# A change to a kernel

A Trainium2 kernel in raw Bass. Each change is traced through the code before it is run; then its result is given, and at the end why.

## The inputs

From the reference program:

~~~python
D_MODEL = 2048
BATCH = 1
SEQ = 256
DEPTH = 1
CONV_CH = 1024
CONV_K = 31
N_HEADS = 8
QK_NOPE = 128
QK_ROPE = 64
V_HEAD = 128
QK_HEAD = QK_NOPE + QK_ROPE
Q_LORA = 768
KV_LORA = 512
ATTN_CH = N_HEADS * V_HEAD
MIX_WIDTH = CONV_CH + ATTN_CH
IN_COLS = 2 * CONV_CH + Q_LORA + KV_LORA + QK_ROPE
ROPE_THETA = 10000.0
Q_BLOCK = 128
D_FF = ((8 * D_MODEL // 3 + 255) // 256) * 256
EPS = 1e-6
POOL_WIDTH = D_MODEL // 2
POOL_WINDOWS = (2, 4, 8, 16)
POOL_GROUP = POOL_WIDTH // len(POOL_WINDOWS)
LRU_WIDTH = D_MODEL // 2
LRU_HEADS = 8
LRU_HEAD_DIM = LRU_WIDTH // LRU_HEADS
CONV_WIDTH = 4
LRU_C = 8.0
MIX_WIDTH_2 = POOL_WIDTH + LRU_WIDTH
IN_PROJ_WIDTH = POOL_WIDTH + 2 * LRU_WIDTH
PEER_HEADS = 8
PEER_N_KEYS = 128
PEER_N_EXPERTS = PEER_N_KEYS * PEER_N_KEYS
PEER_D_KEY = 256
PEER_HALF = PEER_D_KEY // 2
PEER_TOPK = 16
PEER_CHUNK = 128
_drawn_inputs = setup_inputs
def setup_inputs(seed=0):
    out = dict(first_inputs(seed))
    for name, value in second_inputs(seed + 1).items():
        if name != "x":
            out[name + "_2"] = value
    return out
def setup_inputs(seed=0):
    import zlib
    import numpy as np
    out = dict(_drawn_inputs(seed))
    spreads = {}
    factors = {'conv_ln_b': 3.154,
     'norm1_g_2': 3.928,
     'pool_b_2': 7.617,
     'pool_scale_2': 18.987,
     'conv_b_2': 12.506,
     'gate_a_b_2': 64.0,
     'gate_x_b_2': 50.406,
     'norm2_g_2': 30.272,
     'norm_f_g_2': 7.851}
    for name, (base, spread) in spreads.items():
        noise = np.random.default_rng([zlib.crc32(name.encode()), seed]).standard_normal(out[name].shape)
        drawn = base * np.exp(spread * noise) if base else spread * noise
        out[name] = __import__('jax').numpy.asarray(drawn.astype(out[name].dtype))
    for name, factor in factors.items():
        out[name] = (out[name] * factor).astype(out[name].dtype)
    return out
~~~

## The kernel

This version passes the check below. Parts that the changes do not touch are left out, as marked.

~~~python
from contextlib import ExitStack
import numpy as np
import concourse.bass as bass
from concourse import mybir
ALU = mybir.AluOpType
ACT = mybir.ActivationFunctionType
AX = mybir.AxisListType
F32 = mybir.dt.float32
F32R = mybir.dt.float32r
I32 = mybir.dt.int32
U32 = mybir.dt.uint32
P = 128
S = 256
TT = S // P
D = 2048
DT = D // P
# ... lines 17 to 26 left out
EPS = 1e-6
# ... lines 28 to 34 left out
PH = 8
NKEY = 128
TOPK = 16
HSLOTS = TT * TOPK
SLOTS = PH * HSLOTS
# ... lines 40 to 65 stand in the diff
UNIT = 2048
KU = 8
CG = 256
HCH = 16
CHUNKS = [(c, min(HCH, FT - c)) for c in range(0, FT, HCH)]
def unit_plan():
    seq = [("in1", 26, True), ("kraw", 1, False), ("uq", HEADS, False), ("ukv", HEADS // 2, False), ("out1", 16, True)]
# ... lines 73 to 79 stand in the diff
        unit[name], piece[name], plain[name] = len(free), n_piece, n_plain
        for _ in range(n):
            loads.append({"kraw": 2, "uq": 4}.get(name, 1) + (loads[-RING] if len(loads) >= RING else 0))
# ... lines 83 to 89 left out
UNIT0, PIECE0, PLAIN0, FREE, LOADS = unit_plan()
# ... lines 91 to 105 left out
def param_columns():
    at, col = {}, 0
    for tile in PARAM_TILES:
        for name, rows in tile:
# ... lines 110 to 112 left out
def build(nc, A, out):
    PC, NPARAM = param_columns()
    n_param_dmas = sum(len(t) for t in PARAM_TILES)
    with ExitStack() as ctx:
        def sem(name):
            return ctx.enter_context(nc.semaphore(name))
        base = -(-nc.sbuf_base // 64) * 64
        place = {}
        at = base
# ... lines 122 to 125 left out
        def sb(name, region, start, shape, dt=F32):
            return nc.alloc_sbuf_tensor_at(name, shape, dt, offset=place[region] + 4 * start)
        raw = sb("raw", "raw", 0, [P, RING, UNIT])
        whi = sb("whi", "whi", 0, [P, 4, KU, P], F32R)
        wlo = sb("wlo", "wlo", 0, [P, 4, KU, P], F32R)
        xhi = sb("xhi", "xhi", 0, [P, DT, S], F32R)
        xlo = sb("xlo", "xlo", 0, [P, DT, S], F32R)
        res = sb("res", "res", 0, [P, DT, S])
        tmp = sb("tmp", "tmp", 0, [P, DT, S])
        mix = sb("mix", "mix", 0, [P, DT, S])
        r_at = [0]
        def keep(name, shape, dt=F32):
            n = int(np.prod(shape[1:]))
            t = sb(name, "rest", r_at[0], shape, dt)
# ... lines 140 to 143 left out
        ident = keep("ident", [P, P])
# ... lines 145 to 151 left out
        small = keep("small", [P, 64])
        x_stat = keep("x_stat", [P, 6])
        halfpi = keep("halfpi", [P, 1])
        iota16 = keep("iota16", [P, TOPK])
# ... lines 156 to 161 stand in the diff
        prow = sb("prow", "tmp", 0, [P, len(PARAM_TILES), P])
        xin = sb("xin", "mix", 0, [P, TT, D])
        xn = sb("xn", "arena", 0, [P, TT, D])
        xsq = sb("xsq", "xlo", 0, [P, TT, D])
# ... lines 166 to 190 left out
        win = sb("win", "arena", 8344, [P, WMAX + S])
        win2 = sb("win2", "arena", 8616, [P, WMAX + S])
        edge = sb("edge", "arena", 8888, [P, len(POOL_WINDOWS), WMAX])
        p_d = tmp[:, 0:8, :]
# ... lines 195 to 208 stand in the diff
        cand = sb("cand", "spare", 256, [P, TOPK * TOPK])
        cand2 = sb("cand2", "spare", 512, [P, TOPK * TOPK])
        top_v = sb("top_v", "spare", 768, [P, 2, TOPK])
# ... lines 212 to 215 left out
        cposi = sb("cposi", "spare", 896, [P, 2, TOPK], I32)
        cposf = sb("cposf", "spare", 928, [P, 2, TOPK])
        pl_all = ctx.enter_context(nc.psum_tensor("pl", [P, 2048], F32))
# ... lines 219 to 225 stand in the diff
        pos_in = sem("pos_in")
        slot_full = [sem(f"slot_full{n}") for n in range(RING)]
        w_hi = sem("w_hi")
        w_lo = sem("w_lo")
        piece_used = sem("piece_used")
        plain_used = sem("plain_used")
# ... lines 232 to 271 left out
        o_done = sem("o_done")
        o_ready = sem("o_ready")
        gate_scaled = sem("gate_scaled")
# ... lines 275 to 282 stand in the diff
        out1_ready = sem("out1_ready")
        res1_ready = sem("res1_ready")
        silu_ready = sem("silu_ready")
# ... lines 286 to 304 left out
        out2_ready = sem("out2_ready")
        tok_T = sem("tok_T")
        tok_r = sem("tok_r")
        key_T = sem("key_T")
        key_ready = sem("key_ready")
        wq_ready = sem("wq_ready")
        sc_done = sem("sc_done")
        sc_ready = sem("sc_ready")
        sel_max = sem("sel_max")
        sel_exp = sem("sel_exp")
        sel_ready = sem("sel_ready")
# ... lines 316 to 322 stand in the diff
        fin_sq = sem("fin_sq")
        fin_inv = sem("fin_inv")
        fin_rstd = sem("fin_rstd")
        fin_out = sem("fin_out")
        stored = sem("stored")
        dve_step = sem("dve_step")
        const_step = sem("const_step")
        def landed(unit):
            return 16 * LOADS[unit]
# ... lines 332 to 335 left out
        def two_tiles(a, g, i=None):
            return a[:, 2 * g:2 * g + 2, :] if i is None else a[:, bass.ds(i * 4 + 2 * g, 2), :]
# ... lines 338 to 341 left out
        def plain(unit, *shape):
            n = int(np.prod(shape))
            v = raw[:, unit % RING, 0:n]
            if len(shape) == 2:
                return v.rearrange("p (a b) -> p a b", a=shape[0])
            return v.rearrange("p (a b c) -> p a b c", a=shape[0], b=shape[1])
        IN1_COLS = [c for j in range(4) for c in (j * CG, CONV_CH + j * CG)] + [2 * CONV_CH + j * CG for j in range(5)]
        IN2_COLS = [CONV_CH + j * CG for j in range(4)] + [j * CG for j in range(4)] + [2 * CONV_CH + j * CG for j in range(4)]
        def in2_unit(g):
            name, first = ("in2a", 0) if g < 8 else ("in2b", 8) if g < 11 else ("in2c", 11)
# ... lines 352 to 354 left out
        def _(sp):
            for t in range(TT):
                sp.dma_start(xin[:, t, :], A["x"][0, t * P:(t + 1) * P, :]).then_inc(x_in[t], 16)
            def slot_free(unit, i=None, step=0):
                if unit < RING:
                    return
                split, count = FREE[unit - RING]
# ... lines 362 to 371 left out
            def group(unit, w, cols):
                for half in range(2):
                    slot_free(unit + half)
                    split_unit(unit + half, block_of(w, half * KU, KU, cols))
            def groups(unit, n, parts, halves_first=False):
                for m in range(4):
                    j, half = (m % 2, m // 2) if halves_first else (m // 2, m % 2)
                    w, cols, step, k0, k = parts[j]
                    slot_free(unit + m)
                    split_unit(unit + m, block_of(w, k0 + half * k, k, cols), k)
                with sp.Fori(1, n) as i:
                    for j, (w, cols, step, k0, k) in enumerate(parts):
                        for half in range(2):
                            u = unit + 2 * j + half
                            slot_free(u + RING, i, 8)
                            src = w[0, (k0 + half * k) * P:(k0 + (half + 1) * k) * P, bass.ds(i * step + cols, CG)]
                            split_unit(u, src.rearrange("(k p) c -> p k c", p=P), k)
# ... lines 389 to 413 left out
            for m in range(HEADS):
# ... lines 415 to 417 left out
                for a in range(2):
                    for at, c, m in ((a * NOPE, 0, NOPE), (2 * NOPE + a * ROPE, NOPE, ROPE)):
                        src = block_of(A["w_uq"], half * QLT // 2, QLT // 2, (2 * n + a) * QK + c, m)
                        sp.dma_start(w[:, :, at:at + m], src).then_inc(slot_full[u % RING], 16)
            for n in range(HEADS // 2):
# ... lines 423 to 425 left out
                sp.dma_start(plain(u, KVT, c), block_of(A["w_ukv"], 0, KVT, n * c, c)).then_inc(slot_full[u % RING], 16)
# ... lines 427 to 436 left out
            for n, w in enumerate(("gate_a_w_2", "gate_x_w_2")):
                u = UNIT0["gates"] + n
                slot_free(u)
                sp.dma_start(plain(u, 8, P), A[w][0].rearrange("h p c -> p h c")).then_inc(slot_full[u % RING], 16)
            for n in range(8, 12):
                if n == 11:
                    u = UNIT0["pool"]
                    slot_free(u)
# ... lines 445 to 466 stand in the diff
            def link(ins):
                steps[0] += 1
                ins.then_inc(const_step, 1)
                pool.wait_ge(const_step, steps[0])
# ... lines 471 to 495 left out
            for m, name in enumerate(WIDE):
# ... lines 497 to 502 left out
                nc.gpsimd.tensor_tensor(sq_sum[:], a, b, ALU.add).then_inc(sq_added, 1)
                pool.wait_ge(sq_added, 7 * m + 1)
                with pool.Fori(1, 4) as i:
                    for j in range(2):
                        pool.wait_ge(norm_sq, i * 2 + (n + j + 1))
                        pool.sem_inc(pool_step, 1)
                        a = sq_r[:, j] if sq is None else two_tiles(sq, j, i)
                        nc.gpsimd.tensor_tensor(sq_sum[:], sq_sum[:], a, ALU.add).then_inc(sq_added, 1)
                        pool.wait_ge(sq_added, i * 2 + (7 * m + j))
                        pool.sem_inc(pool_step, 1)
                if name in POOL_LO:
                    u, n = UNIT0[POOL_LO[name]], PIECE0[POOL_LO[name]]
                    for q in range(4):
                        w = raw[:, (u + q // 2) % RING, 0:KU * CG].rearrange("p (k f c) -> p k f c", k=KU, f=2)
                        pool.wait_ge(w_hi, n + q + 1)
# ... lines 518 to 532 stand in the diff
                    .then_inc(row_full[b], 16)
        @block.tensor
        def _(pe):
            mm = nc.tensor.matmul
# ... lines 537 to 542 left out
            for n in range(8):
# ... lines 544 to 547 left out
                x_tiles(xin, t, f4, pg[n % 3]).then_inc(x_T, 1)
            pe.wait_ge(par_in, 16 * n_param_dmas)
            for t, tile in enumerate(PARAM_TILES):
                rows = sum(r for _, r in tile)
# ... lines 552 to 569 left out
            def wide_total(name):
                n = NI[name]
                pe.wait_ge(norm_inv, n)
                pe.wait_ge(sq_added, 7 * (WIDE.index(name) + 1))
                mm(pnorm, ones[:], sq_sum[:, 0, :], start=True, stop=False)
                mm(pnorm, ones[:], sq_sum[:, 1, :], start=False, stop=True).then_inc(norm_sum, 1)
            def half_group(first, half, banks, xh=xhi, xl=xlo, k=KU, i=None, step=0, arriving=None):
# ... lines 577 to 590 left out
            def group(piece, banks, rest=None, **k):
                half_group(piece, 0, banks, **k)
                if rest:
                    pe.wait_ge(*rest)
                half_group(piece + 2, 1, banks, **k)
            PAIRS = (pl[0:2], pl[2:4])
# ... lines 597 to 602 left out
            def layer(piece, turns, ready, done=0, first=0, **k):
                with pe.Fori(first, turns) as i:
                    for j in range(2):
                        pe.wait_ge(ready, i * 2 + (done + j + 1))
                        group(piece + 4 * j, PAIRS[j], i=i, step=8, **k)
# ... lines 608 to 682 left out
            for hd in range(HEADS):
# ... lines 684 to 697 left out
                mm(pg[1 + hd % 2][:, P:S], v_tok[:, 1, v], probT[:, b + S:b + S + P], start=False, stop=True,
                   skip_group_check=True).then_inc(o_done, 1)
# ... lines 700 to 746 left out
            pe.sem_inc(plain_used, 2)
# ... lines 748 to 751 left out
            pe.wait_ge(slot_full[u % RING], landed(u))
# ... lines 753 to 762 left out
                last.then_inc(pool_done, 1)
            pe.wait_ge(pool_done, 4)
# ... lines 765 to 805 stand in the diff
                    pe.wait_ge(sc_ready, 2 * (n - 1))
                for m in range(4):
                    t, half = m // 2, m % 2
# ... lines 809 to 816 stand in the diff
            last.then_inc(rstd_T, 1)
            pe.wait_ge(norm_inv, NI["n2"] + 1)
            for m in range(8):
# ... lines 820 to 822 left out
                elif m == 5:
                    pe.wait_ge(sc_ready, 2)
                elif m >= 6:
                    pe.wait_ge(tok_r, m - 1)
                bank = pg[f4] if t == 0 else pl[3 - m % 2]
# ... lines 828 to 831 left out
            queries(1)
            pe.wait_ge(tok_r, 8)
            peer_scores(1)
# ... lines 835 to 840 stand in the diff
            def copy(o, i):
                return nc.scalar.activation(o, i, ACT.Copy)
            def four(bank):
                return bank[:].rearrange("p (a b) -> p a b", a=4)
            def two(bank):
                return bank[:].rearrange("p (a b) -> p a b", a=2)
            def norm_squares(n, src, sq):
                tiles = NORMS[n][1]
                for t in range(0, tiles, 4):
                    e = min(t + 4, tiles)
                    activation(sq[:, t:e, :], src[:, t:e, :], ACT.Square).then_inc(norm_sq, 1)
            def norm_root(n):
# ... lines 853 to 855 left out
                activation(rstd[:], invms[:], ACT.Sqrt).then_inc(norm_rstd, 1)
            def weights_hi(unit, piece, k=KU, i=None, step=0, halves=(0, 1)):
                for half in halves:
                    u = unit + half
                    act.wait_ge(slot_full[u % RING], landed(u) if i is None else i * (2 * step) + landed(u))
                    w = raw[:, u % RING, 0:k * CG].rearrange("p (k f c) -> p k f c", k=k, f=2)
                    for f in range(2):
                        n = piece + 2 * half + f
                        if n >= 4:
                            act.wait_ge(piece_used, n - 3 if i is None else i * step + (n - 3))
                        copy(whi[:, n % 4, 0:k, :], w[:, :, f, :]).then_inc(w_hi, 1)
# ... lines 867 to 907 left out
            PAIRS = (pl[0:2], pl[2:4])
# ... lines 909 to 952 left out
            def exponentials(hd):
# ... lines 954 to 958 left out
                activation(prob[:, b:b + P], score[:, b:b + P], ACT.Exp, bias=small[:, m:m + 1],
                           accum_out=small[:, m + 2:m + 3]).then_inc(exp_ready, 1)
                activation(prob[:, b + P:b + 3 * P], score[:, b + P:b + 3 * P], ACT.Exp, bias=small[:, m + 1:m + 2],
                           accum_out=small[:, m + 3:m + 4]).then_inc(exp_ready, 1)
# ... lines 963 to 991 left out
            def layer(name, turns, ready, dst, sq):
# ... lines 993 to 1067 left out
            for hd in range(8):
# ... lines 1069 to 1071 left out
                activation(l_r[:, hd, :], pg[hd % 3][:, 0:S], ACT.Sigmoid, bias=col("gate_a_b_2", hd)).then_inc(gates_ready, 1)
                activation(l_i[:, hd, :], pg[hd % 3][:, S:2 * S], ACT.Sigmoid, bias=col("gate_x_b_2", hd)).then_inc(gates_ready, 1)
# ... lines 1074 to 1077 left out
            for hd in range(8):
                activation(l_m[:, hd, :], l_r[:, hd, :], ACT.Tanh, scale=small[:, 16 + hd:17 + hd]).then_inc(decay, 1)
            act.wait_ge(decay, 8)
            for hd in range(8):
                activation(l_r[:, hd, :], l_r[:, hd, :], ACT.Exp, scale=small[:, 8 + hd:9 + hd]).then_inc(decay, 1)
            in2_hi(10)
            gelu(9)
            for hd in range(8):
                act.wait_ge(mult_arg, hd + 1)
                activation(l_m[:, hd, :], l_m[:, hd, :], ACT.Sqrt).then_inc(mult_ready, 1)
# ... lines 1088 to 1090 left out
            act.wait_ge(piece_used, PIECE0["out2"])
            for t in range(0, DT, 4):
                act.wait_ge(*((pool_y, t + 4) if t < 8 else (lru_y, t - 4)))
                copy(xhi[:, t:t + 4, :], mix[:, t:t + 4, :]).then_inc(x_hi, 1)
# ... lines 1095 to 1123 stand in the diff
                bank = four(pl[2 + n % 2])
                for t in range(TT):
                    copy(sc[t][:, n], bank[:, 2 * t:2 * t + 2]).then_inc(sc_ready, 1)
            def gate_exp(t, n):
                act.wait_ge(sel_max, t * PH + n + 1)
                at = t * HROWS + n * TOPK
# ... lines 1130 to 1140 stand in the diff
            for m in range(8):
                act.wait_ge(tok_T, m + 1)
# ... lines 1143 to 1167 stand in the diff
            steps = [0]
            def link(ins):
                steps[0] += 1
                ins.then_inc(dve_step, 1)
                dve.wait_ge(dve_step, steps[0])
            def norm_inverse(n, d):
# ... lines 1174 to 1177 left out
                V.reciprocal(invms[:], meansq[:]).then_inc(norm_inv, 1)
# ... lines 1179 to 1186 left out
            def weights_lo(unit, piece, k=KU, i=None, step=0, between=None, halves=(0, 1)):
                for half in halves:
                    u = unit + half
                    w = raw[:, u % RING, 0:k * CG].rearrange("p (k f c) -> p k f c", k=k, f=2)
                    for f in range(2):
                        n = piece + 2 * half + f
                        dve.wait_ge(w_hi, n + 1 if i is None else i * step + (n + 1))
                        V.tensor_tensor(wlo[:, n % 4, 0:k, :], w[:, :, f, :], whi[:, n % 4, 0:k, :].bitcast(F32), ALU.subtract)\
                            .then_inc(w_lo, 1)
                        if between:
                            between()
# ... lines 1198 to 1331 left out
            def layer(name, turns):
                u, n = UNIT0[name], PIECE0[name]
                weights_lo(u + 2, n + 4)
                with dve.Fori(1, turns) as i:
                    weights_lo(u, n, i=i, step=8)
                    weights_lo(u + 2, n + 4, i=i, step=8)
# ... lines 1338 to 1506 left out
            for g in range(4):
                dve.wait_ge(pool_done, g + 1)
                for f in range(2):
                    t = 2 * g + f
                    V.tensor_scalar(mix[:, t, :], pg[g % 3][:, f * S:(f + 1) * S], col("pool_b_2", t), col("pool_scale_2", t),
                                    ALU.add, ALU.mult).then_inc(pool_y, 1)
# ... lines 1513 to 1516 left out
            for q in range(2):
                input_lo("out2", mix, (4 * q,))
                for hd in range(4 * q, 4 * q + 4):
                    if hd % 2 == 0:
                        dve.wait_ge(gelu_ready, hd // 2 + 1)
                    V.tensor_tensor(mix[:, 8 + hd, :], l_xc[:, hd, :], l_gelu[:, hd, :], ALU.mult).then_inc(lru_y, 1)
# ... lines 1523 to 1525 left out
            dve.wait_ge(x_lo, 4 * (SPLITS["out2"] + 1))
            def out2_out(g, i=None):
                dve.wait_ge(piece_used, pc + 4 * (g + 1) if i is None else i * 8 + (pc + 4 * (g + 1)))
# ... lines 1529 to 1532 left out
                last.then_inc(out2_ready, 1)
                dve.wait_ge(out2_ready, 2 + g + 1 if i is None else i * 2 + (2 + g + 1))
                t = gain2 + 2 * g
# ... lines 1536 to 1558 stand in the diff
            def best(sets):
                for s, rest, v, ix in sets:
                    last = V.max(v[:, 0:8], s)
# ... lines 1562 to 1572 left out
            def best_keys(t, n):
                dve.wait_ge(sc_ready, 2 * n + t + 1)
                best([(sc[t][:, n, m, :], work[:, m, :], top_v[:, m, :], top_i[:, m, :]) for m in range(2)])
                V.tensor_copy(top_f[:], top_i[:])
                link(V.tensor_tensor(cand[:].rearrange("p (a b) -> p a b", a=TOPK),
                                     wide(top_v[:, 0, :], 2, [P, TOPK, TOPK]),
                                     wide(top_v[:, 1, :], 1, [P, TOPK, TOPK]), ALU.add))
            def choose(t, n):
# ... lines 1581 to 1584 left out
                at = t * HROWS + n * TOPK
# ... lines 1586 to 1597 left out
                for half in range(2):
                    last = V.tensor_reduce(cposf[:, half, :], picks[half], AX.X, ALU.add)
                link(last)
                V.scalar_tensor_tensor(expert[:, at:at + TOPK], cposf[:, 0, :], float(NKEY), cposf[:, 1, :],
# ... lines 1602 to 1624 stand in the diff
                    last = V.tensor_tensor(qh[:, n % 2, half, :], pl[n % 2][:, half * S:(half + 1) * S], rstd[:], ALU.mult)
                last.then_inc(wq_ready, 1)
            def row_weights(t, half):
                first = t * HROWS + half * 4 * TOPK
                s4 = small[:, 8 * half:8 * half + 4]
                g3 = gate[:, first:first + 4 * TOPK].rearrange("p (s k) -> p s k", k=TOPK)
                dve.wait_ge(sel_exp, t * PH + half * 4 + 4)
                link(V.tensor_reduce(s4, g3, AX.X, ALU.add))
                link(V.reciprocal(s4, s4))
# ... lines 1634 to 1701 stand in the diff
        'conv_b_2', 'gate_a_w_2', 'gate_a_b_2', 'gate_x_w_2', 'gate_x_b_2', 'lru_lambda_2', 'w_out_2', 'norm2_g_2',
        'peer_wq_2', 'peer_keys1_2', 'peer_keys2_2', 'peer_u_2', 'peer_v_2', 'norm_f_g_2']
def kernel(**inputs):
# ... lines 1705 to 1716 left out
~~~

## The check

Each version is built for the chip and then run in the instruction-level simulator with its race detector on. The run must end, and the outputs must be finite and agree with the reference within bounds. A version can fail by a data race, a semaphore race, a deadlock, NaN or inf, wrong values, a read of memory that it has not written, or a refusal by the build. The simulator fills memory that was never written with NaN and refuses most reads of bytes that still belong to an earlier tile.

## Change 1, to the kernel above

~~~diff
--- before.py
+++ after.py
@@ -40,26 +40,36 @@
 NEG = -3.0e38
 HROWS = PH * TOPK
 def row_order():
-    order = [("u", 0, n, k) for n in range(PH) for k in range(TOPK)]
-    for n in range(PH):
-        for k in range(TOPK):
-            order += [("u", 1, n, k), ("v", 0, n, k)]
-    return order + [("v", 1, n, k) for n in range(PH) for k in range(TOPK)]
+    def rows(table, t, heads):
+        return [(table, t, n, k) for n in heads for k in range(TOPK)]
+    low, high = range(PH // 2), range(PH // 2, PH)
+    order = rows("u", 0, low)
+    for u, v in ((rows("u", 0, high), rows("v", 0, low)), (rows("u", 1, low), rows("v", 0, high)),
+                 (rows("u", 1, high), rows("v", 1, low))):
+        for pair in zip(u, v):
+            order += pair
+    return order + rows("v", 1, high)
+def row_user(table, t, n, k):
+    if table == "u":
+        return "dot"
+    return "sum" if t == 1 and n >= PH // 2 and k % 2 == 0 else "add"
 ROW_ORDER = row_order()
 ROW_AT = {what: j for j, what in enumerate(ROW_ORDER)}
-ROWS_FIRST = 4
-ROWS_ALL = 15
+ROWS_FIRST = 11
+ROWS_ALL = 17
 ROWS_GROW = 64
 def row_buffers():
-    before, uses, plan = {}, {}, []
+    before, uses, count, plan = {}, {}, {}, []
     ring = list(range(ROWS_FIRST))
-    for j in range(len(ROW_ORDER)):
+    for j, what in enumerate(ROW_ORDER):
         if j == ROWS_GROW:
             ring = list(range(ROWS_FIRST, ROWS_ALL)) + ring[j % ROWS_FIRST:] + ring[:j % ROWS_FIRST]
         b = ring[j % ROWS_FIRST if j < ROWS_GROW else (j - ROWS_GROW) % ROWS_ALL]
         uses[b] = uses.get(b, 0) + 1
-        plan.append((b, uses[b], before.get(b, 0)))
-        before[b] = j + 1
+        user = row_user(*what)
+        count[user] = count.get(user, 0) + 1
+        plan.append((b, uses[b], count[user], before.get(b)))
+        before[b] = (user, count[user])
     return plan
 ROW_PLAN = row_buffers()
 RING = 4
@@ -73,7 +83,7 @@
     for j, (_, n) in enumerate(CHUNKS):
         seq += [(f"gu{j}", 2 * n, True), (f"down{j}", 16, True)]
     seq += [("in2a", 16, True), ("gates", 2, False), ("in2b", 6, True), ("pool", 1, False), ("in2c", 2, True),
-            ("out2", 16, True), ("keys", 2, False), ("wq", 16, True)]
+            ("keys", 2, False), ("out2", 16, True), ("wq", 16, False)]
     unit, piece, plain, free, loads = {}, {}, {}, [], []
     n_piece = n_plain = 0
     for name, n, split in seq:
@@ -156,6 +166,7 @@
         gate = keep("gate", [P, SLOTS])
         expert = keep("expert", [P, SLOTS], I32)
         dots = keep("dots", [P, SLOTS])
+        sq_sum_at = r_at[0]
         sq_sum = keep("sq_sum", [P, 2, S])
         sq_r = keep("sq_r", [P, 2, 2, S])
         CPAD = CONV_K - 1
@@ -195,14 +206,13 @@
         l_m = tmp[:, 8:16, :]
         l_r = mix[:, 8:16, :]
         acc = sb("acc", "arena", 0, [P, TT, D])
-        keysT = sb("keysT", "arena", TT * D, [P, 2 * PH, NKEY])
+        keysT = sb("keysT", "tmp", 0, [P, 2 * PH, NKEY])
         gain_d = sb("gain_d", "arena", TT * D + 2 * PH * NKEY, [P, D])
-        zhi = sb("zhi", "tmp", 0, [P, DT, S], F32R)
-        zlo = sb("zlo", "mix", 0, [P, DT, S], F32R)
-        homes = [("xlo", 0), ("xlo", D), ("res", 0), ("res", D)]
-        homes += [("raw", n * UNIT) for n in range(1, RING)]
-        homes += [(region, n * D) for region in ("whi", "wlo", "tmp", "mix") for n in range(2)]
+        homes = [("xlo", 0), ("xlo", D), ("whi", 0), ("whi", D), ("wlo", 0), ("wlo", D), ("tmp", D),
+                 ("arena", 2 * D), ("arena", 4 * D), ("res", 0), ("res", D)]
+        homes += [("raw", n * UNIT) for n in range(RING)] + [("mix", 0), ("mix", D)]
         row = [sb(f"row{n}", region, start, [P, D]) for n, (region, start) in enumerate(homes)]
+        diag = sb("diag", "rest", sq_sum_at, [P, 4, P])
         qh = sq_r
         sc = [sb(f"sc{t}", "xhi", t * 2 * PH * NKEY, [P, PH, 2, NKEY]) for t in range(TT)]
         work = sb("work", "spare", 0, [P, 2, NKEY])
@@ -219,7 +229,7 @@
         pg_all = ctx.enter_context(nc.psum_tensor("pg", [P, 2048], F32))
         pl = [pl_all[:, n * 512:(n + 1) * 512] for n in range(4)]
         pg = [pg_all[:, n * 512:(n + 1) * 512] for n in range(4)]
-        z_at = (sb("z0", "arena", 10240 - D, [P, D]), sb("z1", "raw", 0, [P, D]))
+        z_tok = pg_all
         pnorm = pg[3][:, 0:S]
         x_in = [sem(f"x_in{t}") for t in range(TT)]
         par_in = sem("par_in")
@@ -275,8 +285,6 @@
         silu_scaled = sem("silu_scaled")
         gelu_ready = sem("gelu_ready")
         z_scaled = sem("z_scaled")
-        z_hi = sem("z_hi")
-        z_lo = sem("z_lo")
         zgain_in = sem("zgain_in")
         rstd_T = sem("rstd_T")
         rstd_tok = sem("rstd_tok")
@@ -316,7 +324,13 @@
         gain_in = sem("gain_in")
         pool_step = sem("pool_step")
         row_full = [sem(f"row_full{n}") for n in range(ROWS_ALL)]
-        row_used = sem("row_used")
+        dot_done = sem("dot_done")
+        row_added = sem("row_added")
+        row_summed = sem("row_summed")
+        diag_ready = sem("diag_ready")
+        last_added = sem("last_added")
+        y_ready = sem("y_ready")
+        used_by = {"dot": dot_done, "add": row_added, "sum": row_summed}
         act_ready = sem("act_ready")
         weight_ready = sem("weight_ready")
         z_ready = sem("z_ready")
@@ -445,22 +459,23 @@
                     sp.dma_start(plain(u, 4, 2, 2 * P), A["pool_w_2"][0].rearrange("g (k p) c -> p g k c", p=P))\
                         .then_inc(slot_full[u % RING], 16)
                 group(in2_unit(n), A["w_in_2"], IN2_COLS[n])
-            groups(UNIT0["out2"], 4, [(A["w_out_2"], j * CG, 2 * CG, 0, KU) for j in range(2)])
             for n, w in enumerate(("peer_keys1_2", "peer_keys2_2")):
                 u = UNIT0["keys"] + n
                 slot_free(u)
                 sp.dma_start(plain(u, PH, P), A[w][0].rearrange("h p c -> p h c")).then_inc(slot_full[u % RING], 16)
+            groups(UNIT0["out2"], 4, [(A["w_out_2"], j * CG, 2 * CG, 0, KU) for j in range(2)])
             sp.wait_ge(lru_y, 8)
             sp.dma_start(gain_d[:], A["norm2_g_2"].broadcast_to([P, D])).then_inc(zgain_in, 16)
-            groups(UNIT0["wq"], 4, [(A["peer_wq_2"], j * CG, 2 * CG, 0, KU) for j in range(2)])
+            for n in range(PH):
+                group(UNIT0["wq"] + 2 * n, A["peer_wq_2"], n * CG)
             sp.wait_ge(z_ready, TT)
             sp.dma_start(gain_d[:], A["norm_f_g_2"].rearrange("(a n) -> a n", a=1).broadcast_to([P, D])).then_inc(gain_in, 16)
             for t in range(TT):
-                for half in range(2):
-                    c = slice(half * D // 2, (half + 1) * D // 2)
-                    sp.wait_ge(fin_out, 2 * t + half + 1)
-                    sp.dma_start(out[0, t * P:(t + 1) * P, c], acc[:, t, c]).then_inc(stored, 16)
-            sp.wait_ge(stored, 2 * 16 * TT)
+                for q in range(4):
+                    sp.wait_ge(fin_out, 4 * t + q + 1)
+                    sp.dma_start(out[0, t * P:(t + 1) * P, q * 512:(q + 1) * 512], acc[:, t, q * 512:(q + 1) * 512])\
+                        .then_inc(stored, 16)
+            sp.wait_ge(stored, 4 * 16 * TT)
         @block.gpsimd
         def _(pool):
             steps = [0]
@@ -518,15 +533,16 @@
                         nc.gpsimd.tensor_tensor(wlo[:, (n + q) % 4], w[:, :, q % 2, :], whi[:, (n + q) % 4].bitcast(F32),
                                                 ALU.subtract).then_inc(w_lo, 1)
             for j, (table, t, n, k) in enumerate(ROW_ORDER):
-                b, _, used = ROW_PLAN[j]
+                b, _, _, before = ROW_PLAN[j]
                 if table == "u" and k == 0:
                     pool.wait_ge(sel_ready, t * PH + n + 1)
-                if j == 2:
+                if j == ROWS_FIRST - 2:
                     pool.wait_ge(tok_r, 8)
                 if j == ROWS_GROW:
                     pool.wait_ge(sc_ready, 2 * PH)
-                if used:
-                    pool.wait_ge(row_used, used)
+                if before:
+                    user, count = before
+                    pool.wait_ge(used_by[user], count)
                 at = t * HROWS + n * TOPK + k
                 nc.gpsimd.indirect_dma_start(row[b][:], None, A["peer_u_2" if table == "u" else "peer_v_2"][0],
                                              bass.IndirectOffsetOnAxis(ap=expert[:, at:at + 1], axis=0))\
@@ -765,41 +781,37 @@
             pe.sem_inc(plain_used, 1)
             pe.wait_ge(in2_ready, 12)
             group(PIECE0["in2b"] + 12, PAIRS[1])
-            for j in range(2):
-                pe.wait_ge(out2_ready, j + 1)
-                group(PIECE0["out2"] + 4 * j, PAIRS[j], arriving="out2")
-            layer(PIECE0["out2"], 4, out2_ready, first=1)
+            pe.wait_ge(out2_ready, 1)
+            half_group(PIECE0["out2"], 0, PAIRS[0], arriving="out2")
             pe.wait_ge(pool_y, 8)
             for n in range(4):
                 u = UNIT0["keys"] + n // 2
                 pe.wait_ge(slot_full[u % RING], landed(u))
-                if n == 3:
-                    pe.wait_ge(key_ready, 1)
                 for f in range(4):
-                    last = nc.tensor.transpose(pg[n % 3][:, f * P:(f + 1) * P], plain(u, PH, P)[:, n % 2 * 4 + f, :], ident[:])
+                    last = nc.tensor.transpose(pg[n][:, f * P:(f + 1) * P], plain(u, PH, P)[:, n % 2 * 4 + f, :], ident[:])
                 last.then_inc(key_T, 1)
             pe.wait_ge(key_T, 4)
             pe.sem_inc(plain_used, 2)
-            wide_total("n2")
-            pe.wait_ge(z_lo, 8)
-            def queries(n):
-                bank, first = pl[n % 2], PIECE0["wq"] + 4 * n
-                pe.wait_ge(wq_ready, n + 1)
-                for half in range(2):
-                    for f in range(2):
-                        m = first + 2 * half + f
-                        q = bank[:, f * S:(f + 1) * S]
-                        pe.wait_ge(w_hi, m + 1)
-                        for t in range(KU):
-                            x = half * KU + t
-                            mm(q, whi[:, m % 4, t, :], zhi[:, x, :], start=(half == 0 and f == 0 and t == 0), stop=False,
-                               skip_group_check=True)
-                            mm(q, whi[:, m % 4, t, :], zlo[:, x, :], start=False, stop=False, skip_group_check=True)
-                        pe.wait_ge(w_lo, m + 1)
-                        for t in range(KU):
-                            last = mm(q, wlo[:, m % 4, t, :], zhi[:, half * KU + t, :], start=False,
+            half_group(PIECE0["out2"] + 2, 1, PAIRS[0], arriving="out2")
+            pe.wait_ge(out2_ready, 2)
+            group(PIECE0["out2"] + 4, PAIRS[1])
+            layer(PIECE0["out2"], 4, out2_ready, first=1)
+            pe.wait_ge(key_ready, 4)
+            pe.wait_ge(z_scaled, 8)
+            def queries(n, halves=(0, 1)):
+                bank = pl[n % 2]
+                for half in halves:
+                    if half == 0:
+                        pe.wait_ge(wq_ready, n + 1)
+                    u = UNIT0["wq"] + 2 * n + half
+                    pe.wait_ge(slot_full[u % RING], landed(u))
+                    w = plain(u, KU, 2, P)
+                    for t in range(KU):
+                        for f in range(2):
+                            first = half == 0 and t == 0 and f == 0
+                            last = mm(bank[:, f * S:(f + 1) * S], w[:, t, f, :], mix[:, half * KU + t, :], start=first,
                                       stop=(half == 1 and t == KU - 1), skip_group_check=True)
-                        last.then_inc(piece_used, 1)
+                    last.then_inc(plain_used, 1)
             def peer_scores(n):
                 pe.wait_ge(wq_ready, n + 3)
                 if n >= 2:
@@ -809,8 +821,9 @@
                     last = mm(pl[2 + n % 2][:, m * P:(m + 1) * P], qh[:, n % 2, half, t * P:(t + 1) * P], keysT[:, half * PH + n, :],
                               start=True, stop=True)
                 last.then_inc(sc_done, 1)
-            queries(0)
-            pe.wait_ge(key_ready, 4)
+            queries(0, (0,))
+            wide_total("n2")
+            queries(0, (1,))
             peer_scores(0)
             for t in range(TT):
                 last = nc.tensor.transpose(pl[3][:, t * P:(t + 1) * P], rstd[:, t * P:(t + 1) * P], ident[:])
@@ -835,6 +848,29 @@
             for n in range(2, PH):
                 queries(n)
                 peer_scores(n)
+            def add_row(t, n, k):
+                b, use, at, _ = ROW_PLAN[ROW_AT["v", t, n, k]]
+                pe.wait_ge(diag_ready, at)
+                pe.wait_ge(row_full[b], 16 * use)
+                last_row = (n, k) == (PH - 1, TOPK - 1)
+                for q in range(4):
+                    last = mm(pl[q], diag[:, (at - 1) % 4, :], row[b][:, q * 512:(q + 1) * 512],
+                              start=(t == 1 and n == 0 and k == 0), stop=last_row, skip_group_check=True)
+                    if t == 1 and last_row:
+                        last.then_inc(last_added, 1)
+                if not (t == 1 and last_row):
+                    last.then_inc(row_added, 1)
+            pe.wait_ge(sc_ready, 2 * PH)
+            for q in range(4):
+                mm(pl[q], ident[:], acc[:, 0, q * 512:(q + 1) * 512], start=True, stop=False, skip_group_check=True)
+            for n in range(PH):
+                for k in range(TOPK):
+                    add_row(0, n, k)
+            pe.wait_ge(fin_sq, 1)
+            for n in range(PH):
+                for k in range(TOPK):
+                    if row_user("v", 1, n, k) == "add":
+                        add_row(1, n, k)
         @block.scalar
         def _(act):
             activation = nc.scalar.activation
@@ -1095,29 +1131,27 @@
                 if t == 0:
                     gelu(11)
             u, pc = UNIT0["out2"], PIECE0["out2"]
-            def query_input(g, i=None):
+            def query_squares(g, i=None):
                 act.wait_ge(z_scaled, g + 1 if i is None else i * 2 + (g + 1))
-                copy(two_tiles(zhi, g, i), two_tiles(mix, g, i)).then_inc(z_hi, 1)
                 if g >= 2 or i is not None:
                     k = 7 * WIDE.index("n2") + g - 2
                     act.wait_ge(sq_added, max(k, 7 * WIDE.index("n2") + 1) if i is None else i * 2 + k)
                 activation(sq_r[:, g % 2], two_tiles(res, g, i), ACT.Square).then_inc(norm_sq, 1)
+            for n in range(4):
+                act.wait_ge(key_T, n + 1)
+                copy(keysT[:, 4 * n:4 * n + 4, :], four(pg[n])).then_inc(key_ready, 1)
             weights_hi(u + 2, pc + 4)
-            query_input(0)
+            query_squares(0)
             weights_hi(u + 4, pc + 8)
-            query_input(1)
+            query_squares(1)
             weights_hi(u + 6, pc + 12)
-            query_input(2)
+            query_squares(2)
             with act.Fori(2, 4) as i:
                 weights_hi(u, pc, i=i, step=8)
-                query_input(-1, i)
+                query_squares(-1, i)
                 weights_hi(u + 2, pc + 4, i=i, step=8)
-                query_input(0, i)
-            weights_hi(UNIT0["wq"], PIECE0["wq"])
-            query_input(7)
-            for n in range(4):
-                act.wait_ge(key_T, n + 1)
-                copy(keysT[:, 4 * n:4 * n + 4, :], four(pg[n % 3])).then_inc(key_ready, 1)
+                query_squares(0, i)
+            query_squares(7)
             norm_root(NI["n2"])
             def score_copy(n):
                 act.wait_ge(sc_done, n + 1)
@@ -1130,11 +1164,21 @@
                 g = gate[:, at:at + TOPK]
                 activation(g, g, ACT.Exp).then_inc(sel_exp, 1)
             def gelu_dots(t, half):
-                act.wait_ge(row_used, ROW_AT["u", t, half * 4 + 3, TOPK - 1] + 1)
+                act.wait_ge(dot_done, t * HROWS + (half + 1) * 4 * TOPK)
                 at = t * HROWS + half * 4 * TOPK
                 d = dots[:, at:at + 4 * TOPK]
                 activation(d, d, ACT.Gelu_apprx_tanh).then_inc(act_ready, 1)
-            weights_hi(UNIT0["wq"] + 2, PIECE0["wq"] + 4)
+            def weight_matrix(t, n, k):
+                at = ROW_PLAN[ROW_AT["v", t, n, k]][2]
+                if n % 4 == 0 and k <= 1:
+                    act.wait_ge(weight_ready, 2 * t + n // 4 + 1)
+                if at > 4:
+                    act.wait_ge(row_added, at - 4)
+                c = t * HROWS + n * TOPK + k
+                activation(diag[:, (at - 1) % 4, :], ident[:], ACT.Copy, scale=dots[:, c:c + 1]).then_inc(diag_ready, 1)
+            def final_root(t):
+                act.wait_ge(fin_inv, t + 1)
+                activation(small[:, 36 + t:37 + t], small[:, 34 + t:35 + t], ACT.Sqrt).then_inc(fin_rstd, 1)
             score_copy(0)
             act.wait_ge(rstd_T, 1)
             copy(small[:, 56:56 + TT], pl[3][:, 0:TT * P].rearrange("p (t c) -> p t c", t=TT)[:, :, 0]).then_inc(rstd_tok, 1)
@@ -1143,25 +1187,44 @@
                 t, f4 = m // 4, m % 4
                 copy(acc[:, t, f4 * 512:(f4 + 1) * 512], pg[f4] if t == 0 else pl[3 - m % 2]).then_inc(tok_r, 1)
             for n in range(1, PH):
-                if n + 1 < PH:
-                    weights_hi(UNIT0["wq"] + 2 * (n + 1), PIECE0["wq"] + 4 * (n + 1))
                 score_copy(n)
-            for n in range(PH):
+            for n in range(PH // 2 + 1):
                 gate_exp(0, n)
-                if n == 5:
-                    gelu_dots(0, 0)
-            gate_exp(1, 0)
+            gelu_dots(0, 0)
+            for n in range(PH // 2):
+                for k in range(TOPK):
+                    weight_matrix(0, n, k)
+                    if k == 9:
+                        gate_exp(*((0, n + 5) if n < 3 else (1, 0)))
             gelu_dots(0, 1)
-            for n in range(1, PH):
-                gate_exp(1, n)
-                if n == 5:
-                    gelu_dots(1, 0)
+            for n in range(PH // 2, PH):
+                for k in range(TOPK):
+                    weight_matrix(0, n, k)
+                    if k == 9:
+                        gate_exp(1, n - 3)
+            act.wait_ge(row_added, HROWS)
+            copy(acc[:, 0, :], pl_all[:]).then_inc(y_ready, 1)
+            act.wait_ge(y_ready, 1)
+            activation(pl_all[:], acc[:, 0, :], ACT.Square, accum_out=small[:, 32:33]).then_inc(fin_sq, 1)
+            gelu_dots(1, 0)
+            for n in range(PH // 2):
+                for k in range(TOPK):
+                    weight_matrix(1, n, k)
+                    if k == 9 and n < 3:
+                        gate_exp(1, n + 5)
+                    if n == 1 and k == 0:
+                        final_root(0)
             gelu_dots(1, 1)
-            for t in range(TT):
-                act.wait_ge(row_used, ROW_AT["v", t, PH - 1, TOPK - 1] + 1)
-                activation(z_at[t][:], acc[:, t, :], ACT.Square, accum_out=small[:, 32 + t:33 + t]).then_inc(fin_sq, 1)
-                act.wait_ge(fin_inv, t + 1)
-                activation(small[:, 36 + t:37 + t], small[:, 34 + t:35 + t], ACT.Sqrt).then_inc(fin_rstd, 1)
+            activation(small[:, 60:61], halfpi[:], ACT.Sqrt)
+            for n in range(PH // 2, PH):
+                for k in range(TOPK):
+                    if row_user("v", 1, n, k) == "add":
+                        weight_matrix(1, n, k)
+            for q in range(4):
+                act.wait_ge(y_ready, q + 2)
+                activation(pl[q], acc[:, 1, q * 512:(q + 1) * 512], ACT.Square, accum_out=small[:, 40 + q:41 + q])\
+                    .then_inc(fin_sq, 1)
+            final_root(1)
         @block.vector
         def _(dve):
             V = nc.vector
@@ -1536,23 +1599,14 @@
                 gains = par[:, t:t + 2] if i is None else par[:, bass.ds(i * 4 + t, 2)]
                 V.tensor_tensor(two_tiles(mix, g, i), two_tiles(res, g, i), gains.unsqueeze(2).broadcast_to([P, 2, S]), ALU.mult)\
                     .then_inc(z_scaled, 1)
-            def query_input(g, i=None):
-                dve.wait_ge(z_hi, g + 1 if i is None else i * 2 + (g + 1))
-                V.tensor_tensor(two_tiles(zlo, g, i), two_tiles(mix, g, i), two_tiles(zhi, g, i).bitcast(F32), ALU.subtract)\
-                    .then_inc(z_lo, 1)
             weights_lo(u + 2, pc + 4)
             out2_out(0)
             with dve.Fori(1, 4) as i:
                 weights_lo(u, pc, i=i, step=8)
                 out2_out(-1, i)
-                query_input(-2, i)
                 weights_lo(u + 2, pc + 4, i=i, step=8)
                 out2_out(0, i)
-                query_input(-1, i)
-            weights_lo(UNIT0["wq"], PIECE0["wq"])
             out2_out(7)
-            query_input(6)
-            query_input(7)
             norm_scale(NI["n2"], D)
             def wide(ap, axis, shape):
                 return ap.unsqueeze(axis).broadcast_to(shape)
@@ -1602,23 +1656,21 @@
                                        ALU.mult, ALU.add).then_inc(sel_ready, 1)
                 dve.wait_ge(sel_ready, t * PH + n + 1)
             def product(t, n, k):
-                j = ROW_AT["u", t, n, k]
-                b, use, _ = ROW_PLAN[j]
+                b, use, _, _ = ROW_PLAN[ROW_AT["u", t, n, k]]
                 at = t * HROWS + n * TOPK + k
                 dve.wait_ge(row_full[b], 16 * use)
-                V.tensor_tensor_reduce(row[b][:], row[b][:], z_at[t][:], 1.0, 0.0, ALU.mult, ALU.add, dots[:, at:at + 1])\
-                    .then_inc(row_used, 1)
-            def accumulate(t, n, k):
-                j = ROW_AT["v", t, n, k]
-                b, use, _ = ROW_PLAN[j]
-                at = t * HROWS + n * TOPK + k
+                V.tensor_tensor_reduce(row[b][:], row[b][:], z_tok[:], 1.0, 0.0, ALU.mult, ALU.add, dots[:, at:at + 1])\
+                    .then_inc(dot_done, 1)
+            def sum_row(n, k):
+                b, use, count, _ = ROW_PLAN[ROW_AT["v", 1, n, k]]
+                at = HROWS + n * TOPK + k
                 dve.wait_ge(row_full[b], 16 * use)
-                if n or k:
-                    dve.wait_ge(row_used, j if t else j - 1)
-                V.scalar_tensor_tensor(acc[:, t, :], row[b][:], dots[:, at:at + 1], acc[:, t, :], ALU.mult, ALU.add)\
-                    .then_inc(row_used, 1)
+                if count > 1:
+                    dve.wait_ge(row_summed, count - 1)
+                V.scalar_tensor_tensor(acc[:, 1, :], row[b][:], dots[:, at:at + 1], acc[:, 1, :], ALU.mult, ALU.add)\
+                    .then_inc(row_summed, 1)
             def queries(n):
-                dve.wait_ge(piece_used, PIECE0["wq"] + 4 * (n + 1))
+                dve.wait_ge(plain_used, PLAIN0["wq"] + 2 * (n + 1))
                 if n >= 2:
                     dve.wait_ge(sc_done, n - 1)
                 for half in range(2):
@@ -1634,68 +1686,77 @@
                 link(V.tensor_tensor(g3, g3, wide(s4, 2, [P, 4, TOPK]), ALU.mult))
                 dve.wait_ge(act_ready, 2 * t + half + 1)
                 w = slice(first, first + 4 * TOPK)
-                link(V.tensor_tensor(dots[:, w], gate[:, w], dots[:, w], ALU.mult))
-            def final(t):
+                V.tensor_tensor(dots[:, w], gate[:, w], dots[:, w], ALU.mult).then_inc(weight_ready, 1)
+            def final_scale(t):
+                link(V.tensor_scalar(small[:, 34 + t:35 + t], small[:, 32 + t:33 + t], 1.0 / D, EPS, ALU.mult, ALU.add))
+                V.reciprocal(small[:, 34 + t:35 + t], small[:, 34 + t:35 + t]).then_inc(fin_inv, 1)
+            def final_rows(t):
                 dve.wait_ge(gain_in, 16)
-                dve.wait_ge(fin_sq, t + 1)
-                link(V.tensor_scalar(small[:, 34 + t:35 + t], small[:, 32 + t:33 + t], 1.0 / D, EPS, ALU.mult, ALU.add))
-                link(V.reciprocal(small[:, 34 + t:35 + t], small[:, 34 + t:35 + t]))
-                dve.sem_inc(fin_inv, 1)
                 dve.wait_ge(fin_rstd, t + 1)
-                for half in range(2):
-                    c = slice(half * D // 2, (half + 1) * D // 2)
+                for q in range(4):
+                    c = slice(q * 512, (q + 1) * 512)
                     V.scalar_tensor_tensor(acc[:, t, c], acc[:, t, c], small[:, 36 + t:37 + t], gain_d[:, c], ALU.mult, ALU.mult)\
                         .then_inc(fin_out, 1)
-            weights_lo(UNIT0["wq"] + 2, PIECE0["wq"] + 4)
             queries(0)
             best_keys(0, 0)
             choose(0, 0)
             dve.wait_ge(rstd_tok, 1)
             dve.wait_ge(zgain_in, 16)
             dve.wait_ge(tok_r, 4)
-            V.scalar_tensor_tensor(z_at[0][:], acc[:, 0, :], small[:, 56:57], gain_d[:], ALU.mult, ALU.mult).then_inc(z_ready, 1)
+            V.scalar_tensor_tensor(z_tok[:], z_tok[:], small[:, 56:57], gain_d[:], ALU.mult, ALU.mult).then_inc(z_ready, 1)
             dve.wait_ge(z_ready, 1)
-            queries(1)
-            for n in range(PH):
-                t1, n1 = (0, n + 1) if n + 1 < PH else (1, 0)
-                for q in range(4):
-                    for k in range(4 * q, 4 * q + 4):
-                        product(0, n, k)
-                    if q == 0:
-                        best_keys(t1, n1)
-                    elif q == 1:
-                        choose(t1, n1)
-                    m = 2 * n + q // 2 + 1
-                    if q % 2:
-                        if 2 <= m < PH:
-                            queries(m)
-                        if m + 1 < PH:
-                            weights_lo(UNIT0["wq"] + 2 * (m + 1), PIECE0["wq"] + 4 * (m + 1))
-                if n == 5:
-                    row_weights(0, 0)
-            dve.wait_ge(sc_ready, 2 * PH)
+            EVICT = {(0, 1): 1, (0, 8): 2, (0, 13): 3, (1, 1): 4, (1, 8): 5, (1, 13): 6, (2, 1): 7}
+            for n in range(PH // 2):
+                for k in range(TOPK):
+                    product(0, n, k)
+                    if (n, k) in EVICT:
+                        queries(EVICT[n, k])
+                    if k == 5:
+                        best_keys(0, n + 1)
+                    if k == 9:
+                        choose(0, n + 1)
+            for n in range(PH // 2, PH):
+                for k in range(TOPK):
+                    product(0, n, k)
+                    if n == 4 and k == 1:
+                        row_weights(0, 0)
+                    if k == 3:
+                        best_keys(*((0, n + 1) if n + 1 < PH else (1, 0)))
+                    if k == 7:
+                        choose(*((0, n + 1) if n + 1 < PH else (1, 0)))
             dve.wait_ge(tok_r, 8)
-            V.scalar_tensor_tensor(z_at[1][:], acc[:, 1, :], small[:, 57:58], gain_d[:], ALU.mult, ALU.mult).then_inc(z_ready, 1)
+            dve.wait_ge(dot_done, HROWS)
+            V.scalar_tensor_tensor(z_tok[:], acc[:, 1, :], small[:, 57:58], gain_d[:], ALU.mult, ALU.mult).then_inc(z_ready, 1)
             dve.wait_ge(z_ready, 2)
             for n in range(PH):
                 for k in range(TOPK):
                     product(1, n, k)
-                    accumulate(0, n, k)
+                    if k == 1 and n % 4 == 0:
+                        row_weights(n // 4, 1 - n // 4)
                     if n + 1 < PH and k == 3:
                         best_keys(1, n + 1)
                     if n + 1 < PH and k == 7:
                         choose(1, n + 1)
-                    if n == 0 and k == 7:
-                        row_weights(0, 1)
-                    if n == 5 and k == 15:
-                        row_weights(1, 0)
+                    if n == 4 and k == 15:
+                        dve.wait_ge(fin_sq, 1)
+                        final_scale(0)
+                    if n == 5 and k == 5:
+                        final_rows(0)
             row_weights(1, 1)
-            for n in range(PH):
+            dve.wait_ge(weight_ready, 4)
+            for n in range(PH // 2, PH):
                 for k in range(TOPK):
-                    accumulate(1, n, k)
-                    if n == 0 and k == 7:
-                        final(0)
-            final(1)
+                    if row_user("v", 1, n, k) == "sum":
+                        sum_row(n, k)
+            dve.wait_ge(row_summed, PH // 2 * TOPK // 2)
+            for q in range(4):
+                c = slice(q * 512, (q + 1) * 512)
+                dve.wait_ge(last_added, q + 1)
+                V.tensor_tensor(acc[:, 1, c], acc[:, 1, c], pl[q], ALU.add).then_inc(y_ready, 1)
+            dve.wait_ge(fin_sq, 5)
+            link(V.tensor_reduce(small[:, 33:34], small[:, 40:44], AX.X, ALU.add))
+            final_scale(1)
+            final_rows(1)
 _INS = ['x', 'positions', 'pre_mix_norm', 'w_in', 'q_norm', 'w_uq', 'kv_norm', 'w_ukv', 'conv_w', 'conv_b', 'conv_ln_g',
         'conv_ln_b', 'conv_out_norm', 'attn_out_norm', 'w_out', 'post_mix_norm', 'pre_ffn_norm', 'w_gate', 'w_up',
         'w_down', 'post_ffn_norm', 'norm1_g_2', 'w_in_2', 'pool_w_2', 'pool_b_2', 'pool_scale_2', 'conv_w_2',
~~~

### Trace

1. Hunks in order.
- Row plan: order in half-heads; users "dot", "add", "sum"; rings 11 then 17.
- Units: keys before out2, wq unsplit.
- `diag` on `sq_sum`'s words; keysT to `tmp`; `zhi`/`zlo` gone; new row homes; `z_tok = pg_all`.
- Semaphores: `row_used` splits into `dot_done`, `row_added`, `row_summed`; new `diag_ready`, `last_added`, `y_ready`.
- SP: keys first, wq through `group`, stores in quarters.
- Pool: waits by user. PE: keys inside out2, fp32 queries, v rows added in `pl`.
- ACT: keysT copies, diag matrices, final squares. DVE: products from PSUM, half the last v rows, final scaling.

2. Homes, in words. `xlo`, `whi`, `wlo`, `tmp`, `mix`, `res` hold 4096 each, so offset D=2048 fits. acc takes arena 0..4096, gain_d 6144..8192, row 7 4096..6144, row 8 8192..10240; the old `z0` ended at 10240. keysT takes `tmp` 0..2048, row 6 `tmp` 2048..4096. `diag` is 4·128=512 words, exactly `sq_sum`'s 2·256. No overlap between live buffers.

3. Is each home dead at its first gather? j=0 waits `sel_ready` 1, which follows `sc_ready`, `sc_done` and hence PE's queries(0), queued after every out2 matmul: `xlo`, `whi`, `wlo`, `tmp` and arena are done with. Rows 9 and 10 are `res`; `if j == ROWS_FIRST - 2: pool.wait_ge(tok_r, 8)` covers its transposes. raw and mix start at j=64 behind `sc_ready` 16, after queries(7).

4. Does keysT overwrite live `p_d` (`tmp[:, 0:8]`)? ACT waits `key_T`, incremented on PE after `pe.wait_ge(pool_y, 8)`, after the pool matmuls. The Trainium skill says matmuls complete in program order. Closed.

5. Slots with keys moved. Units run in2b5, pool, in2c0, in2c1, k0, k1, out2. out2 units 0 and 1 replace in2c; units 2 and 3 replace the keys and wait `plain_used`. PE's half 0 needs unit 0, then come the keys, then `sem_inc(plain_used, 2)`. ACT has pieces 0..3 before blocking on `key_T`; out2's own first `weights_hi` is in left-out lines. The second group has all inputs because half 1 ran with `arriving`. No cycle.

6. pg banks for keys: 0..3, no longer modulo 3. Readers before are pool_y 8; `wide_total` writes pg[3] only after `key_ready` 4, so ACT's copy of bank 3 is over.

7. Queries. `plain(u, KU, 2, P)` has the same (k f c) layout as the split units; `group(..., n * CG)` covers 8·256 columns. Both operands are F32. First matmul starts the bank once, f=1 finds its bits clear and overwrites. `mix` is complete through `z_scaled` 8, which also follows out2_out(7)'s reading of pl. `last.then_inc(plain_used, 1)` per unit meets DVE's `PLAIN0["wq"] + 2 * (n + 1)`.

8. `wq_ready`: queries(0) waits 1, peer_scores(0) waits 3, so two increments precede DVE's queries(0). Their line is left out. PE now asks before `wide_total`; an increment inside `norm_scale` would stall, but no printed line puts it there. Left open as residual risk.

9. z in PSUM. ACT copies pg[0..3] to acc[:,0], `tok_r` 4 orders DVE's in-place scale. One PSUM input beside SBUF gain_d is legal, fp32 output is a 4-byte write. The product has row in SBUF and z_tok in PSUM: one again. Later transposes go to `pl`; nobody writes pg until z for t=1, behind `dot_done` 128 and `tok_r` 8.

10. Counts. v rows with t=0: add 1..128. t=1, heads 0..3: 129..192; heads 4..7 odd k: 193..224; even k are sums 1..32. PE, ACT and the plan share this order. Diag slot (at-1)%4 waits `row_added` at-4: at=5 waits 1, at=224 waits 220. The very last row (7,15) is odd, so add; it increments `last_added` four times and nobody waits `row_added` 224.

11. Accumulation. `ident` times acc[:,0] starts each of four banks after `sc_ready` 16; queries' evictions precede through peer_scores(7)'s `wq_ready` 10. Row (0,0) of t=1 starts again after `fin_sq` 1, so ACT's Square into pl_all is finished. diag is diagonal, so its transpose is itself and each row gets its own weight. Increment on q=3 suffices under in-order matmuls.

12. Deadlock, early. DVE product(0,0,1) needs j=1, then queries(1) lets peer_scores(1) go; best_keys(0,1) at k=5 waits `sc_ready` 3. queries(7) sits at (2,1), before row 64, and ACT's score copies precede any gate_exp. j=9's `tok_r` 8 needs only ACT copies. Clear.

13. Deadlock, middle. row_weights(0,0) at (4,1): sel_exp 4 and gelu on dot_done 64, both met. gate_exp(0,5) stands after v index 9; its choose is at (4,7), j=78, inside the first 17 buffers. gate_exp(0,6), v index 25: product index 23, j=110, reuses j=93, v index 14. gelu_dots(0,1): j=190 reuses j=173, index 54 of 63. weight_ready 2 comes at t=1 (0,1), j=194, reusing index 56. Progress holds.

14. Deadlock, late. DVE at t=1 (4,1) waits act_ready 3, behind ACT's `row_added` 128: v index 63 is j=319, and j=322 was issued. final_scale(0) at (4,15): j=350 reuses v(1,0) index 6; weight_ready 3 is out. final_root(0) at index 16 waits fin_inv 1; final_rows(0) at (5,5), j=362, reuses index 12, reachable. row_weights(1,1) waits gelu_dots(1,1), behind index 63, whose u rows are all issued. Then v rows alternate sum and add, each consumed in j order.

15. Tail. sum_row chains on `row_summed`; 4·16//2=32 matches. acc[:,1]+pl[q] waits `last_added` q+1, ACT waits y_ready q+2 (one from t=0), then overwrites pl[q]. `fin_sq` reaches 5, DVE sums small 40..43. Act's increment of y_ready precedes DVE's through the t=1 chain. gain_d reloads after z_ready 2. Stores: 4·16·2 matches.

16. ACT legality: Copy with a per-partition scale is what the Trainium skill allows ACTIVATE (scale as a [128,1] operand). The dummy Sqrt into small[:,60] reads `halfpi`, set up earlier; no printed reader of that column.

17. Weighing: no fault met on the printed lines. The riskiest new access is PE's reuse of `pl` for t=1 beside ACT's Square, closed by `pe.wait_ge(fin_sq, 1)`; the hidden `wq_ready` base is the remaining doubt. The forecast is that it passes.

Verdict before the run: it passes the check (chance of passing: 76 in 100).

### Result

The version passed the check. It also gave the right result on a Trainium2 chip.

## Why change 1 passed

A near version failed with a data race:

~~~text
RaceCondition: Single-core race (core 0)
READ(dots_72) without proper synchronization with prior op WRITE(dots_72) which is Activation instruction #999, but this READ is only synchronized with Activation instructions through #995.
Prior Instruction I-11248 : ACT Activation wait:S[dot_done]>=256 out=[dt.float32@dots_72_set+192:[[256, 128], [1, 64]]] in=[dt.float32@dots_72_set+192:[[256, 128], [1, 64]], 0, 1, 0] func=ActivationFunctionType.Gelu_apprx_tanh  update:S[act_ready]++1
[cut]
~~~

From that version to this one:

~~~diff
--- before.py
+++ after.py
@@ -1171,5 +1171,5 @@
             def weight_matrix(t, n, k):
                 at = ROW_PLAN[ROW_AT["v", t, n, k]][2]
-                if n % 4 == 0 and k == 0:
+                if n % 4 == 0 and k <= 1:
                     act.wait_ge(weight_ready, 2 * t + n // 4 + 1)
                 if at > 4:
~~~

The easiest place to break is the last half of token tile 1, heads 4 to 7. Before it, ACT runs `gelu_dots(1, 1)` in place on `dots`, then DVE's `row_weights(1, 1)` multiplies by the gate and increments `weight_ready` to 4. Each diag matrix reads `dots` as a scale.

In that half, ACT calls `weight_matrix` only where `row_user` says "add". Even `k` are "sum" rows, so the first call is (1, 4, 1). The near version waited only under `n % 4 == 0 and k == 0`, a call that never comes there, so ACT never waited for `weight_ready` 4. The other three halves call `k == 0` and were safe.

The message fits: the prior write is the Gelu with `wait:S[dot_done]>=256` on 64 columns at `+192`, exactly `gelu_dots(1, 1)`. The reader is not named in the part shown, but the printed code leaves only ACT's diag instruction: DVE's `row_weights(1, 1)` waits for `act_ready` 4 and its `sum_row` comes after `weight_ready` 4. The numbers agree: the diag of (1, 4, 1) is number 193 and waits for `row_added` 189, and diag 189 lies four ACT instructions before the Gelu, as #995 does before #999. Being later on ACT's queue did not count as ordering in the checker.

`k <= 1` makes (1, 4, 1) wait for 2·1 + 4//4 + 1 = 4. That increment sits on DVE's write, which follows `act_ready` 4, so the one wait covers both writes.

The rule, that a same-engine read after write on ACT needs a wait or an explicit drain between the two, is read off the message's "without proper synchronization"; the Trainium skill's Vector engine page measured stale reads, with no semaphore between, for a ScalarE accumulator output used as the next scale.

The trace in hindsight. The recounts hold: 128, 192, 224 and 32 in step 10, j=78, 110, 190 and 194 in step 13, j=319, 322, 350 and 362 in step 14. But the pass is only partly earned: no step asks who waits for `weight_ready` 4 on ACT. Step 10 notes that even `k` are sums, and step 14 follows `weight_ready` 3, yet neither joins that split with `n % 4 == 0 and k <= 1`. Step 17 names the `pl` reuse instead. Steps 5 and 8 rested on left-out lines, the first out2 `weights_hi` and the `wq_ready` increments; the pass settles that neither stalls the run.

To carry over. When a change skips some trips of a loop that holds a conditional wait, find the first trip still made in each section and check that the wait's condition is true there, even if the earlier write is on the same engine.
